# A change to a kernel

A Trainium2 kernel in Tile. Each change is traced through the code before it is run; then its result is given, and at the end why.

## The inputs

From the reference program:

~~~python
D_MODEL = 1024
BATCH = 1
SEQ = 1024
DEPTH = 1
DEC_BATCH = 8
DEC_SEQ = 1
PAST_LEN = 8192
PAGE_SIZE = 128
LRU_WIDTH = D_MODEL
LRU_BLOCKS = 16
LRU_BLOCK = LRU_WIDTH // LRU_BLOCKS
CONV_W = 4
LRU_C = 8.0
N_HEADS = 16
N_KV = 4
HEAD_DIM = D_MODEL // N_HEADS
GROUP = N_HEADS // N_KV
WINDOW = 128
Q_W = N_HEADS * HEAD_DIM
KV_W = N_KV * HEAD_DIM
N_MEM = 256
N_XHEADS = 4
XHEAD_DIM = D_MODEL // N_XHEADS
XW = N_XHEADS * XHEAD_DIM
N_BRANCH = 3
D_FF = -(-8 * D_MODEL // (3 * 256)) * 256
LN_EPS = 1e-5
ALPHA = (2 * DEPTH) ** 0.25
BETA = (8 * DEPTH) ** -0.25
COL_WIDTHS = (LRU_WIDTH, LRU_WIDTH, Q_W, KV_W, KV_W, XW, N_BRANCH * D_MODEL)
SPLIT_IDX = [int(c) for c in np.cumsum(COL_WIDTHS)[:-1]]
IN_COLS = int(sum(COL_WIDTHS))
kernel_name = "hybrid_rglru_swa_memxattn_decode_step"
_drawn_inputs = setup_inputs
def setup_inputs(seed: int = 0) -> dict:
    key = jax.random.key(seed)
    ks = iter(jax.random.split(key, 40))
    nrm = lambda shape, s=1.0: jax.random.normal(next(ks), shape, jnp.float32) * s
    L = DEPTH
    a_init = jax.random.uniform(next(ks), (L, LRU_WIDTH), jnp.float32, 0.9, 0.999)
    return {
        "x_prompt": nrm((BATCH, SEQ, D_MODEL)),
        "x_sample": nrm((DEC_BATCH, DEC_SEQ, D_MODEL)),
        "state_conv": nrm((L, DEC_BATCH, CONV_W - 1, LRU_WIDTH)),
        "state_h": nrm((L, DEC_BATCH, LRU_WIDTH)),
        "cache_win_k": nrm((L, DEC_BATCH, WINDOW, N_KV, HEAD_DIM)),
        "cache_win_v": nrm((L, DEC_BATCH, WINDOW, N_KV, HEAD_DIM)),
        "cache_mem_k": nrm((L, DEC_BATCH, N_MEM, N_XHEADS, XHEAD_DIM)),
        "cache_mem_v": nrm((L, DEC_BATCH, N_MEM, N_XHEADS, XHEAD_DIM)),
        "mem_prompt": nrm((BATCH, N_MEM, D_MODEL)),
        "w_mem_kv": nrm((L, D_MODEL, 2 * XW), D_MODEL ** -0.5),
        "w_in": nrm((L, D_MODEL, IN_COLS), D_MODEL ** -0.5),
        "b_gates": nrm((L, N_BRANCH, D_MODEL), 0.02),
        "conv_w": nrm((L, CONV_W, LRU_WIDTH), CONV_W ** -0.5),
        "conv_b": nrm((L, LRU_WIDTH), 0.02),
        "lru_wa": nrm((L, LRU_BLOCKS, LRU_BLOCK, LRU_BLOCK), LRU_BLOCK ** -0.5),
        "lru_ba": nrm((L, LRU_WIDTH), 0.02),
        "lru_wx": nrm((L, LRU_BLOCKS, LRU_BLOCK, LRU_BLOCK), LRU_BLOCK ** -0.5),
        "lru_bx": nrm((L, LRU_WIDTH), 0.02),
        "lru_lambda": jnp.log(a_init) - jnp.log1p(-a_init),
        "sinks": nrm((L, N_HEADS), 0.5),
        "w_branch": nrm((L, N_BRANCH, D_MODEL, D_MODEL), D_MODEL ** -0.5),
        "w_out": nrm((L, D_MODEL, D_MODEL), BETA * D_MODEL ** -0.5),
        "ln1_g": 1.0 + nrm((L, D_MODEL), 0.02),
        "ln1_b": nrm((L, D_MODEL), 0.02),
        "w_gate_up": nrm((L, D_MODEL, 2 * D_FF), D_MODEL ** -0.5),
        "w_down": nrm((L, D_FF, D_MODEL), BETA * D_FF ** -0.5),
        "ln2_g": 1.0 + nrm((L, D_MODEL), 0.02),
        "ln2_b": nrm((L, D_MODEL), 0.02),
    }
def setup_inputs(seed=0):
    import zlib
    import numpy as np
    out = dict(_drawn_inputs(seed))
    spreads = {}
    factors = {'b_gates': 37.608,
     'lru_ba': 8.0,
     'lru_bx': 7.369,
     'sinks': 30.685,
     'ln1_g': 2.716,
     'ln1_b': 2.797,
     'ln2_g': 7.88,
     'ln2_b': 8.752}
    for name, (base, spread) in spreads.items():
        noise = np.random.default_rng([zlib.crc32(name.encode()), seed]).standard_normal(out[name].shape)
        drawn = base * np.exp(spread * noise) if base else spread * noise
        out[name] = __import__('jax').numpy.asarray(drawn.astype(out[name].dtype))
    for name, factor in factors.items():
        out[name] = (out[name] * factor).astype(out[name].dtype)
    return out
~~~

## The kernel

This version passes the check below. Parts that the changes do not touch are left out, as marked.

~~~python
import math
from collections import deque
from contextlib import ExitStack
from functools import partial
from itertools import chain
import concourse.bass as bass
import concourse.tile as tile
from concourse import mybir
F32 = mybir.dt.float32
F32R = mybir.dt.float32r
AF = mybir.ActivationFunctionType
ALU = mybir.AluOpType
AX = mybir.AxisListType
PSUM = bass.MemoryType.PSUM
DRAM = bass.MemoryType.DRAM
P = 128
D = 1024
KT = D // P
TP = 1024
NB = 8
T = TP + NB
CH = ((0, 384), (384, 384), (768, 264))
# ... lines 23 to 32 stand in the diff
QS = 272
UNITS = (
    ("xq", 0), ("lru", 0), ("gate", 0), ("xq", 1), ("lru", 1), ("gate", 1), ("xq", 2), ("lru", 2), ("gate", 2),
    ("xq", 3), ("lru", 3), ("gate", 3), ("k", 0), ("lru", 4), ("v", 0), ("q", 0), ("lru", 5), ("gate", 4),
# ... lines 37 to 42 stand in the diff
NEG = -1.0e30
GELU_C = math.sqrt(2.0 / math.pi)
GELU_A = math.sqrt(0.044715)
V_BG, V_CW, V_CB, V_BA, V_BX, V_LAM = 0, 24, 56, 64, 72, 80
V_G1, V_B1, V_G2, V_B2, V_SNK, V_SNKD, V_EPS, V_N = 88, 96, 104, 112, 120, 136, 137, 138
class Builder:
    def __init__(self, ctx, tc, io):
        self.nc = tc.nc
        self.tc = tc
        self.io = io
        self.ctx = ctx
    def slot(self, kind, c, name, which, n=None):
        tag = f"{kind}{c}"
        return self.slots[which].tile([P, n or CH[c][1]], F32R, tag=tag, name=name, bufs=8)
    def bank(self, tag, name):
        return self.psum.tile([P, 512], F32, tag=tag, name=name, bufs=BANKS[tag])
    def split(self, hi, lo, src):
        ins = self.nc.scalar.copy(hi, src).ins
        self.nc.vector.tensor_sub(lo, src, hi.bitcast(F32))
        return ins
    def split_scaled(self, hi, lo, src, scale):
        nc = self.nc
        nc.scalar.mul(hi, src, scale)
        nc.vector.scalar_tensor_tensor(lo, src, scale, hi.bitcast(F32), op0=ALU.mult, op1=ALU.subtract)
    def half_raw(self, src, n, name):
        r = self.wpool.tile([P, D // 2], F32, tag="raw", name=name, bufs=6)
        self.last_load = self.nc.sync.dma_start(r[:, :n], src).ins
        return r
# ... lines 71 to 73 left out
    def weights(self, src, n, name):
        out = []
        for e, o in enumerate(range(0, n, D // 2)):
            nh = min(D // 2, n - o)
            raw = self.half_raw(src[:, o:o + nh], nh, f"{name}r{e}_")
            hi, lo = self.half_pair(f"{name}{e}_")
            self.last_split = self.split(hi[:, :nh], lo[:, :nh], raw[:, :nh])
            out += [(hi[:, i:i + P], lo[:, i:i + P]) for i in range(0, nh, P)]
        return out
    def mm3(self, ps, terms, closes=True):
        nc = self.nc
        last = len(terms) - 1
        for i, ((sh, sl), (mh, ml)) in enumerate(terms):
            nc.tensor.matmul(ps, sh, mh, start=i == 0, stop=False)
            nc.tensor.matmul(ps, sh, ml, start=False, stop=False)
            self.last_mm = nc.tensor.matmul(ps, sl, mh, start=False, stop=closes and i == last).ins
    def mm_tile(self, w, act, c, name, tag="mm", nk=KT):
        n = CH[c][1]
        ps = self.bank(tag, name)
        self.mm3(ps[:, :n], [(w[k], act[k][c]) for k in range(nk)])
        return ps[:, :n]
    def load_branch(self, br, c):
        act = self.act.setdefault(br, [[None] * 3 for _ in range(KT)])
        t0, n = CH[c]
        for k in range(KT):
            hi, lo = (self.slot(e, c, f"b{br}{e}{k}_{c}", br == "s") for e in "HL")
            self.nc.sync.dma_start(lo.bitcast(F32), self.scr[br][:, k, t0:t0 + n])
            self.split(hi, lo, lo.bitcast(F32))
            act[k][c] = (hi, lo)
    def setup(self):
        nc, ctx, tc, io = self.nc, self.ctx, self.tc, self.io
        self.cst = ctx.enter_context(tc.tile_pool(name="cst", bufs=1))
        self.psum = ctx.enter_context(tc.tile_pool(name="psum", bufs=1, space=PSUM))
        self.dram = ctx.enter_context(tc.tile_pool(name="scr", bufs=1, space=DRAM))
        self.ident = self.cst.tile([P, P], F32, name="ident")
        self.ones = self.cst.tile([P, P], F32R, name="ones")
# ... lines 110 to 116 stand in the diff
        nc.sync.dma_start(self.ident, io["cst"][:, 0:P])
    def zt(self, name):
        return self.z.tile([P, T], F32, tag="z", name=name, bufs=9)
    def x_quarter(self, kh, th, p):
        t = self.zt(f"x{kh}{th}{p}")
        self.x_loaded = self.nc.sync.dma_start(t, self.io["xQ"][kh, 2 * th + p]).ins
        return t
    def combos(self, load, quarter):
        nc = self.nc
        ts = [[None] * 7, [None] * 7]
        for i in reversed(range(7)):
            for p in range(2):
                ts[p][i] = tuple(self.tp.tile([P, 4, QS], F32R, tag="t", name=f"t{e}{i}_{p}", bufs=28) for e in "hl")
        raw, t = [{}, {}], [{}, {}]
        def keep(i, p, src, sign=1.0):
            hi, lo = (a[:, :, :QN] for a in ts[p][i])
            src = src.rearrange("p (k n) -> p k n", k=4)
            if sign < 0:
                self.split_scaled(hi, lo, src, sign)
            else:
                self.split(hi, lo, src)
        def fetch(*where):
            for p in range(2):
                for kh, th in where:
                    raw[p][kh, th] = self.x_quarter(kh, th, p)
# ... lines 142 to 171 left out
    def fast_load(self, u, src0, src1):
        h = D // 2
        st = {"raw": [[None, None], [None, None]], "u": u}
        def load(*halves):
            for j, e in halves:
                src = (src0, src1)[j]
                st["raw"][j][e] = self.half_raw(src[:, e * h:(e + 1) * h], h, f"ur{u}_{j}{e}")
        st["load"] = load
        return st
    def fast_quarter(self, st, i):
        nc, ((a11, a12), (a21, a22)), u = self.nc, st["raw"], st["u"]
        if i in (1, 2, 4, 5):
            src = self.w1.tile([P, D // 2], F32, tag="sum", name=f"us{u}_{i}", bufs=3)
            a, b = {1: (a21, a22), 2: (st.get(1), a11), 4: (a11, a21), 5: (st.get(2), a12)}[i]
            nc.vector.tensor_add(src, a, b)
            st[i] = src
        else:
            src = {0: a11, 3: a12, 6: a22}[i]
        hi, lo = self.half_pair(f"u{u}_{i}")
        self.split(hi, lo, src)
        st["q", i] = hi, lo
    def fast_product(self, st, i, p, ts, ps, opens):
        nc = self.nc
        sh, sl = st["q", i]
        th, tl = ts[p][i]
        mm = partial(nc.tensor.matmul, ps, skip_group_check=not opens)
        for k in range(4):
            w, xh, xl = slice(k * P, (k + 1) * P), th[:, k, :QN], tl[:, k, :QN]
# ... lines 200 to 202 left out
    def fast_step(self, st, i, ts, finish):
        nc, u = self.nc, st["u"]
        cols = lambda th, p: slice(HT * th + QN * p, HT * th + QN * (p + 1))
        small = lambda tag, p: self.w1.tile([P, QN], F32, tag=tag, name=f"{tag}{u}_{p}", bufs=2)
# ... lines 207 to 224 left out
                nc.vector.tensor_add(st["za"][:, cols(0, p)], c, st["s", 0, p])
            elif i == 4:
                nc.vector.scalar_tensor_tensor(st["zb"][:, cols(1, p)], b, -1.0, st["s", 1, p], op0=ALU.mult,
                                               op1=ALU.subtract)
            elif i == 5:
                nc.vector.tensor_add(st["za"][:, cols(1, p)], d, st["s", 2, p])
# ... lines 231 to 240 left out
        nc, io, tc = self.nc, self.io, self.tc
# ... lines 242 to 246 left out
        self.side, self.pumped = (deque(), deque()), 0
        n = len(UNITS)
        finish = [Finish(self, kind, j) for kind, j in UNITS]
        st = {}
        def load(u):
            a, b = finish[u].rows
            st[u] = self.fast_load(u, io["win"][a], io["win"][b])
            if u:
                st[u]["load"]((0, 0), (0, 1), (1, 0), (1, 1))
# ... lines 256 to 262 left out
        todo = [(u, i) for u in range(n) for i in range(7)]
        ahead = 3
# ... lines 265 to 280 left out
        hi = self.zt(f"hi_{name}{m}")
        zp, hp = z[:, :TP], hi[:, :TP]
        nc.scalar.mul(hp.bitcast(F32R), zp, scale)
        nc.vector.scalar_tensor_tensor(zp.bitcast(F32R), zp, scale, hp, op0=ALU.mult, op1=ALU.subtract)
# ... lines 285 to 287 left out
        nc, io = self.nc, self.io
# ... lines 289 to 308 left out
        nc, io = self.nc, self.io
# ... lines 310 to 317 left out
        nc, io = self.nc, self.io
# ... lines 319 to 341 left out
        for tt, ps in enumerate(pv):
# ... lines 343 to 407 left out
        last = None
# ... lines 409 to 422 left out
    def win_load(self, kv):
        nc, ph = self.nc, self.ph
        rows = lambda i: slice((i % 2) * 64, (i % 2) * 64 + 64)
# ... lines 426 to 431 left out
            st = ph.tile([P, TP], F32R, tag="st", name=f"st{kv}_{g}", bufs=6)
# ... lines 433 to 438 left out
    def win_scores(self, kv, ops, b):
        nc = self.nc
        nk = 2 if b else 1
        n = nk * P
        k0 = max(b - 1, 0) * P
        msk = self.mask[:, 256 - n:]
        ks, q, _ = ops
        snk = self.nsnk[:, 4 * kv:4 * kv + 4]
        st = self.sm.tile([P, 12], F32, tag="bst", name=f"bst{kv}_{b}", bufs=4)
        p = self.ph.tile([P, 4, 257], F32, tag="p", name=f"bp{kv}_{b}", bufs=3)
        pg = [p[:, g, :n] for g in range(4)]
# ... lines 450 to 472 left out
    def win_values(self, kv, ops, b, pg):
        nc = self.nc
        nk, vs = len(range(max(b - 1, 0), b + 1)), ops[2]
# ... lines 476 to 486 left out
        for i in range(2):
            ob = self.ph.tile([64, 256], F32, tag="ob", name=f"bob{kv}_{b}_{i}", bufs=4)
            o = ov[:, i * 256:(i + 1) * 256]
            nc.scalar.copy(ob, o[64:128, :])
            nc.vector.tensor_add(ob, o[0:64, :], ob)
            dst = self.scr["s"][:, 2 * kv + i, b * P:(b + 1) * P].rearrange("(e d) t -> d e t", e=2)
            nc.sync.dma_start(dst, ob.rearrange("p (e t) -> p e t", e=2))
    def windows(self, fill):
        self.mask = self.ph.tile([P, 256], F32, tag="mask", name="mask", bufs=1)
        self.nc.sync.dma_start(self.mask, self.io["cst"][:, P:P + 256])
        nxt, last = self.win_load(0), None
        fill(2)
        for kv in range(4):
            ops = nxt
            for b in range(8):
                pg = self.win_scores(kv, ops, b)
                if last:
                    fill(1)
                    self.win_values(*last)
                last = kv, ops, b, pg
                if b == 4 and kv < 3:
                    nxt = self.win_load(kv + 1)
        fill(1)
        self.win_values(*last)
    def product(self, step, br, m, c, wb, gate):
        nc = self.nc
# ... lines 513 to 528 stand in the diff
        ops = {}
        for m, c in order:
            if m == 0 and (c or br != "s"):
                self.load_branch(br, c)
            if c == 0:
                gate = self.gp.tile([P, T], F32, tag="gate", name=f"gt{br}{m}", bufs=2)
                nc.sync.dma_start(gate, self.scr["g"][:, 8 * n_ + m, :])
                ops[m] = self.weights(self.io["wbr"][8 * n_ + m], D, f"wb{br}{m}"), gate
            self.product(step, br, m, c, *ops[m])
            yield
    def lru_consts(self):
        nc = self.nc
        lam = self.vec[:, V_LAM:V_LAM + KT]
# ... lines 542 to 544 left out
        e, z, z2, acc, t = (w[:, 24 + 8 * i:32 + 8 * i] for i in range(5))
        self.nsnk = self.cst.tile([P, 16], F32, name="nsnk")
        nc.vector.tensor_scalar_mul(self.nsnk, self.vec[:, V_SNK:V_SNK + 16], -1.0)
        self.hbg = self.cst.tile([P, 24], F32, name="hbg")
        nc.vector.tensor_scalar_mul(self.hbg, self.vec[:, V_BG:V_BG + 24], 0.5)
        nc.vector.tensor_scalar_mul(self.hba, self.vec[:, V_BA:V_BA + 8], 0.5)
        nc.vector.tensor_scalar_mul(self.hbx, self.vec[:, V_BX:V_BX + 8], 0.5)
        nc.vector.scalar_tensor_tensor(t, lam, -1.0, lam, op0=ALU.mult, op1=ALU.max)
        nc.scalar.activation(e, t, AF.Exp, scale=-1.0)
# ... lines 554 to 563 left out
        nc.vector.scalar_tensor_tensor(t, acc, 2.0, t, op0=ALU.mult, op1=ALU.add)
# ... lines 565 to 567 left out
    def lru_setup(self):
        self.scv = self.cst.tile([P, KT, 3, NB], F32, name="scv")
        self.scvo = self.cst.tile([P, KT, 3, NB], F32, name="scvo")
        self.sh = self.cst.tile([P, KT, NB], F32, name="sh")
# ... lines 572 to 578 left out
        nc, io = self.nc, self.io
# ... lines 580 to 583 left out
    def lru(self, m, xr, yr):
        nc, io, vec = self.nc, self.io, self.vec
# ... lines 586 to 591 left out
        nc.scalar.activation(xc, xr, AF.Identity, bias=col(V_CB), scale=cw[3])
# ... lines 593 to 601 left out
        wgh, wgl = (self.z.tile([P, 256], F32R, tag=f"wg{e}", name=f"wg{e}{m}", bufs=1) for e in "hl")
        self.split(wgh, wgl, wr)
        a, ti = self.zt(f"tr{m}"), self.zt(f"ti{m}")
        for c, (t0, n) in enumerate(THIRDS):
            xch, xcl = (self.z.tile([P, n], F32R, tag=f"xc{e}", name=f"xc{e}{m}_{c}", bufs=1) for e in "hl")
# ... lines 607 to 615 left out
        th = self.zt(f"th{m}")
        nc.scalar.activation(th, a, AF.Tanh, bias=sp2, scale=sp2)
        yield
        nc.scalar.activation(a, a, AF.Exp, bias=sp4n, scale=sp4n)
        yield
        sq = self.zt(f"sq{m}")
        nc.scalar.activation(sq, th, AF.Sqrt)
        stt(th, a, 1.0, th, op0=ALU.add, op1=ALU.mult)
        yield
        stt(sq, a, 1.0, sq, op0=ALU.add, op1=ALU.mult)
        nc.gpsimd.tensor_scalar(a, th, -1.0, 1.0, op0=ALU.mult, op1=ALU.add)
        yield
        stt(ti, ti, 0.5, sq, op0=ALU.mult, op1=ALU.mult)
# ... lines 629 to 636 left out
        nc.scalar.activation(g, yr, AF.Square, scale=GELU_A)
        yield
        stt(g, g, 1.0, yr, op0=ALU.add, op1=ALU.mult)
        nc.scalar.activation(g, g, AF.Tanh, scale=GELU_C)
# ... lines 641 to 643 left out
        stt(g, sq, 0.5, g, op0=ALU.mult, op1=ALU.mult)
# ... lines 645 to 647 left out
        rows = self.sm.tile([NB, 256], F32, tag="drow", name=f"drow_{name}{m0}", bufs=1)
        ps = self.bank("o", f"drt_{name}{m0}")
# ... lines 650 to 654 left out
        nc, io, ph = self.nc, self.io, self.dp
# ... lines 656 to 671 left out
        ps = self.bank("o", f"dct{h}")
# ... lines 673 to 675 left out
        st = self.sm.tile([P, 8], F32, tag="cst", name=f"dcst{h}", bufs=4)
# ... lines 677 to 708 left out
        nc, io, dp = self.nc, self.io, self.dp
        krow = dp.tile([NB, 256], F32, tag="krow", name="krow", bufs=1)
        ps = self.bank("mm", "dkt")
# ... lines 712 to 732 left out
    def dec_win_softmax(self):
        nc, dp = self.nc, self.dp
        ps = self.bank("mm", "dst")
        nc.tensor.transpose(ps[:, :P], self.dec_sc, self.ident)
        pr = dp.tile([P, P], F32, tag="dsp", name="dsp", bufs=1)
        st = self.sm.tile([P, 8], F32, tag="cst", name="dsst", bufs=4)
        snk = self.vec[:, V_SNKD:V_SNKD + 1]
# ... lines 740 to 742 left out
        nc.scalar.activation(pr, ps[:, :P], AF.Exp, bias=st[:, 0:1], scale=1.0, accum_out=st[:, 1:2])
        nc.scalar.activation(st[:, 2:3], snk, AF.Exp, bias=st[:, 0:1], scale=1.0)
# ... lines 745 to 747 left out
        ps = self.bank("mm", "dpt")
        nc.tensor.transpose(ps[:, :P], pr, self.ident)
        nc.scalar.copy(self.dec_sc, ps[:, :P])
    def dec_win_values(self):
        nc, io, dp = self.nc, self.io, self.dp
        out = self.bank("mm", "dso")[:, :P]
        for b in range(NB):
            vv = dp.tile([P, 256], F32, tag="dk", name=f"dsv{b}", bufs=2)
            nc.sync.dma_start(vv, io["cwv"][b])
            nc.sync.dma_start(vv[0:1, :], self.vd[b:b + 1, :])
            for j in range(2):
                o = slice(b * 16 + 8 * j, b * 16 + 8 * j + 8)
                nc.tensor.matmul(out[:, o], vv[:, j * P:(j + 1) * P], self.dec_sc[:, o], start=True, stop=True)
# ... lines 761 to 812 stand in the diff
        for m in range(KT):
            nc.vector.scalar_tensor_tensor(r[m], r[m], self.vec[:, gcol + m:gcol + m + 1], rs, op0=ALU.mult,
                                           op1=ALU.mult)
            emit(m, r[m])
    def norm_step(self):
        if self.norm is not None:
            with self.tc.issue_after(self.last_mm):
                next(self.norm, None)
# ... lines 821 to 835 stand in the diff
            if m == 1:
                nc.vector.tensor_add(s1, r[0], r[1])
            elif m:
                nc.vector.tensor_add(s1, s1, r[m])
            if m:
                nc.gpsimd.tensor_add(s2, s2, sq)
        for m in range(KT):
            ps = product(m, last=m < LATE)
            if m in NORM_AT:
                self.norm_step()
# ... lines 846 to 854 stand in the diff
                with self.tc.issue_after(self.last_mm):
                    c0 = self.bank("o", "c0")[:, :n]
# ... lines 857 to 863 stand in the diff
        nc.tensor.matmul(e1, ones, s1, start=True, stop=False)
# ... lines 865 to 871 stand in the diff
        nc.scalar.activation(rs, rs, AF.Sqrt, bias=self.vec[:, V_EPS:V_EPS + 1])
        for m in range(KT):
            (nc.vector if m < 3 else nc.gpsimd).tensor_sub(r[m], r[m], mu)
        nc.vector.reciprocal(rs, rs)
        self.norm_step()
# ... lines 877 to 980 stand in the diff
        self.wpool = self.ctx.enter_context(pool("wpool"))
# ... lines 982 to 993 stand in the diff
                        next(jobs, None)
                with pool("ph1") as self.ph, pool("dp2") as self.dp:
# ... lines 996 to 1010 stand in the diff
        base, step = {"xq": (28, 1), "q": (16, 1), "k": (24, 1), "v": (26, 1), "gate": (36, 1), "lru": (0, 8)}[kind]
        first = base + (j if kind == "lru" else 2 * j)
        self.rows = first, first + step
    def late(self, dst, ps):
        nc, b = self.b.nc, self.b
        if self.kind == "gate":
            m = 2 * self.j + 1
            nc.scalar.activation(dst, ps, AF.Tanh, bias=b.hbg[:, m:m + 1], scale=-0.5)
        else:
            nc.scalar.mul(dst, ps, -1.0)
    def done(self, za, zb):
        nc, b, io, j = self.b.nc, self.b, self.b.io, self.j
        if self.kind == "gate":
            for z, m in ((za, 2 * j), (zb[:, HT:], 2 * j + 1)):
                nc.scalar.activation(z, z, AF.Tanh, bias=b.hbg[:, m:m + 1], scale=0.5)
            for e, z in enumerate((za, zb)):
                nc.sync.dma_start(b.scr["g"][:, 2 * j + e, :], z)
        elif self.kind == "lru":
            b.side[0].append(b.lru(j, za, zb))
        elif self.kind == "v":
            b.side[0].append(b.v_rows((za, zb)))
        else:
            scale = {"xq": 1.0 / 16.0, "q": 0.125, "k": 1.0}[self.kind]
            sign = -1.0 if self.kind == "q" else 1.0
# ... lines 1035 to 1054 left out
def _pack(i):
# ... lines 1056 to 1062 left out
    def cols(v):
# ... lines 1064 to 1074 left out
    o["wbr"] = np.concatenate([mtiles(f["w_branch"][0, n]) for n in range(3)], axis=0)
    o["wout"] = mtiles(f["w_out"][0])
    o["wgu"] = mtiles(f["w_gate_up"][0])
    o["wdn"] = mtiles(f["w_down"][0])
# ... lines 1079 to 1113 left out
    return tuple(np.ascontiguousarray(a) for a in outs)
def _program():
    import concourse.bacc as bacc
    nc = bacc.Bacc("TRN2", target_bir_lowering=False, num_devices=1, dynamic_dma_scratch_size=1024)
    io = {n: nc.dram_tensor(n, s, F32, kind="ExternalInput").ap() for n, s in _INS.items()}
    io.update({n: nc.dram_tensor(n, s, F32, kind="ExternalOutput").ap() for n, s in _OUTS.items()})
# ... lines 1120 to 1128 left out
~~~

## The check

Each version is built for the chip and then run in the instruction-level simulator with its race detector on. The run must end, and the outputs must be finite and agree with the reference within bounds. A version can fail by a data race, a semaphore race, a deadlock, NaN or inf, wrong values, a read of memory that it has not written, or a refusal by the build. The simulator fills memory that was never written with NaN and refuses most reads of bytes that still belong to an earlier tile. Tile gives a tile its slot at its first write; tiles of one tag take their slots in the order in which the code first writes them, while other ready work may be reordered; a deadlock over slots is found when the kernel is built. The race detector takes semaphore waits and drains, with what follows from them, as order. Queue order serves between TensorE's matmuls and transposes, except in the row-tile case below; on another engine it does not order a compute instruction's write after an earlier compute instruction's read, whatever the distance. It also counts as data races, when nothing orders them, two engines on one PSUM bank and 32-partition quadrant, reads included; two matmuls from different row tiles of one tiling mode into one bank and quadrant; and two Pool instructions in which different Q7 cores both read or both write the same 16 partitions, the cores being counted from each operand's start partition. A wait on an engine's compute instruction covers its earlier compute instructions. Most reads of SBUF or PSUM bytes last written under another tensor's name are refused, padding included.

## Change 1, to the kernel above

~~~diff
--- before.py
+++ after.py
@@ -23,10 +23,9 @@
 NM = 256
 NF = 22
 DEC_AT = (1, 2, 4)
-FPARTS = ((0, 8), (8, 7), (15, 7))
+FIRST = 6
 NORM_AT = (0, 3)
 LATE = 4
-LAST_CH = ((0, 0, 384), (1, 0, 384), (2, 0, 264))
 BANKS = {"mm": 3, "s": 2, "t": 2, "o": 1}
 HT = T // 2
 QN = T // 4
@@ -37,6 +36,8 @@
     ("q", 1), ("lru", 6), ("gate", 5), ("q", 2), ("lru", 7), ("gate", 6), ("q", 3), ("gate", 7), ("gate", 8),
     ("gate", 9), ("gate", 10), ("gate", 11),
 )
+GROUPS = 2
+ENTRIES = ((0, (0,)), (1, (0,)), (0, (1,)), (1, (1,))) + tuple((f, (0, 1)) for f in range(2, NF))
 THIRDS = ((0, 344), (344, 344), (688, 344))
 ALPHA = 2.0 ** 0.25
 LN_EPS = 1e-5
@@ -110,7 +111,7 @@
         self.vec = self.cst.tile([P, V_N], F32, name="vec")
         nc.vector.memset(self.ones.bitcast(F32), 1.0 / D)
         self.shift = self.cst.tile([P, P], F32R, name="shift")
-        nc.vector.memset(self.shift.bitcast(F32), -2.0 / 256)
+        nc.vector.memset(self.shift.bitcast(F32), -1.0 / 256)
     def load_consts(self):
         nc, io = self.nc, self.io
         nc.sync.dma_start(self.vec, io["vec"])
@@ -513,16 +514,17 @@
         t0, n = CH[c]
         ps = self.mm_tile(wb, self.act[br], c, f"br{br}{m}_{c}")
         t = gate[:, t0:t0 + n]
-        dst = self.M[m][:, t0:t0 + n]
-        if step == 0:
-            nc.vector.scalar_tensor_tensor(dst, t, 1.0, ps, op0=ALU.add, op1=ALU.mult)
-            return
-        nc.vector.scalar_tensor_tensor(t, t, 1.0, ps, op0=ALU.add, op1=ALU.mult)
-        nc.vector.tensor_add(dst, dst, t)
-        if step == 2:
-            hi, lo = (self.slot(e, c, f"m{e}{m}_{c}", 0) for e in "HL")
-            self.split(hi, lo, dst)
-            self.merged[m][c] = (hi, lo)
+        if step:
+            nc.vector.scalar_tensor_tensor(t, t, 1.0, ps, op0=ALU.add, op1=ALU.mult)
+        for g in range(GROUPS):
+            a, b = max(t0, g * HT), min(t0 + n, (g + 1) * HT)
+            if a >= b:
+                continue
+            dst = self.H[g][:, m, a - g * HT:b - g * HT]
+            if step:
+                nc.vector.tensor_add(dst, dst, gate[:, a:b])
+            else:
+                nc.vector.scalar_tensor_tensor(dst, gate[:, a:b], 1.0, ps[:, a - t0:b - t0], op0=ALU.add, op1=ALU.mult)
     def branch(self, step, br):
         nc, n_ = self.nc, "asc".index(br)
         order = [(m, c) for c in range(3) for m in range(2)] + [(m, c) for m in range(2, KT) for c in range(3)]
@@ -761,52 +763,108 @@
         res = dp.tile([P, KT, NB], F32, tag="dout", name="dout", bufs=1)
         self.dec_heads(res, out.rearrange("p (b j e g) -> p b j e g", b=NB, j=2, e=2), False)
         nc.sync.dma_start(self.scr["s"][:, :, TP:T], res)
-    def resident(self, src, nk, name, which):
-        nc = self.nc
-        raws = [self.half_raw(src[:, o:min(o + 512, nk * P)], min(512, nk * P - o), f"{name}r{o}")
-                for o in range(0, nk * P, 512)]
+    def wide(self, name):
+        return self.arena.tile([P, HT], F32R, tag="u", name=name, bufs=56)
+    def temp(self, name):
+        return self.late.tile([P, HT], F32, tag="w", name=name, bufs=7)
+    def fetched(self, name):
+        return self.late.tile([P, HT], F32, tag="x", name=name, bufs=2)
+    def load_rows(self, src, name):
+        hi, lo = self.wide(f"{name}h"), self.wide(f"{name}l")
+        self.nc.sync.dma_start(lo.bitcast(F32), src)
+        self.split(hi, lo, lo.bitcast(F32))
+        return hi, lo
+    def streamed(self, src, nk, acts, pss):
+        nc = self.nc
+        for k0 in range(0, nk, 4):
+            n = min(4, nk - k0)
+            w = self.weights(src[:, k0 * P:(k0 + n) * P], n * P, f"sw{self.seq()}_")
+            for c, ps in enumerate(pss):
+                for j, (sh, sl) in enumerate(w):
+                    k = k0 + j
+                    mh, ml = acts[k][c]
+                    nc.tensor.matmul(ps, sh, mh, start=k == 0, stop=False)
+                    nc.tensor.matmul(ps, sh, ml, start=False, stop=False)
+                    self.last_mm = nc.tensor.matmul(ps, sl, mh, start=False, stop=self.closes and k == nk - 1).ins
+    def seq(self):
+        self.count += 1
+        return self.count
+    def pieces(self, pair):
+        return [tuple(a[:, c * QN:(c + 1) * QN] for a in pair) for c in range(2)]
+    def branch_group(self, g):
+        nc, io = self.nc, self.io
+        cols = slice(g * HT, (g + 1) * HT)
+        acts = [self.pieces(self.load_rows(self.scr["s"][:, k, cols], f"bs{g}_{k}")) for k in range(KT)]
+        merged = []
+        for m in range(KT):
+            gate = self.fetched(f"gts{g}_{m}")
+            nc.sync.dma_start(gate, self.scr["g"][:, 8 + m, cols])
+            pss = [self.bank("mm", f"brs{g}_{m}_{c}")[:, :QN] for c in range(2)]
+            self.streamed(io["wbr"][8 + m], KT, acts, pss)
+            if m in NORM_AT:
+                self.norm_step()
+            for c, ps in enumerate(pss):
+                t = gate[:, c * QN:(c + 1) * QN]
+                nc.vector.scalar_tensor_tensor(t, t, 1.0, ps, op0=ALU.add, op1=ALU.mult)
+            dst = self.H[g][:, m, :]
+            (nc.gpsimd if m < 6 else nc.vector).tensor_add(dst, dst, gate)
+            hi, lo = self.wide(f"mh{g}_{m}"), self.wide(f"ml{g}_{m}")
+            self.split(hi, lo, dst)
+            merged.append(self.pieces((hi, lo)))
+        return merged
+    def out_group(self, g, merged, between):
+        nc, io = self.nc, self.io
+        cols = slice(g * HT, (g + 1) * HT)
+        rs = [self.H[g][:, m, :] for m in range(KT)]
+        s1 = self.temp(f"o1s{g}")
+        for m in range(KT):
+            xr = self.fetched(f"xres{g}_{m}")
+            nc.sync.dma_start(xr, io["xT"][:, m, cols])
+            nc.scalar.mul(xr, xr, ALPHA)
+            pss = [self.bank("mm", f"op{g}_{m}_{c}")[:, :QN] for c in range(2)]
+            self.streamed(io["wout"][m], KT, merged, pss)
+            for c, ps in enumerate(pss):
+                o = slice(c * QN, (c + 1) * QN)
+                nc.vector.scalar_tensor_tensor(rs[m][:, o], ps, 0.5, xr[:, o], op0=ALU.mult, op1=ALU.add)
+            self.add_up(s1, rs, m, nc.gpsimd if m < 6 else nc.vector)
+            between(m)
+        def emit(m, v):
+            nc.scalar.activation(v, v, AF.Identity, bias=self.vec[:, V_B1 + m:V_B1 + m + 1])
+        self.norm_start(self.layer_norm(rs, s1, V_G1, emit, f"n1{g}"))
+    def add_up(self, s1, rs, m, eng):
+        if m == 1:
+            eng.tensor_add(s1, rs[0], rs[1])
+        elif m > 1:
+            eng.tensor_add(s1, s1, rs[m])
+    def col_mean(self, s, n, name):
+        nc = self.nc
+        hi, lo = (self.late.tile([P, HT], F32R, tag=f"l{e}", name=f"{name}{e}", bufs=1)[:, :n] for e in "hl")
+        self.split(hi, lo, s)
         out = []
-        for c in range(3):
-            k0, k1 = 3 * c, min(3 * c + 3, nk)
-            n = (k1 - k0) * P
-            hi, lo = (self.slot(e, c, f"{name}{e}{c}", which, n) for e in "HL")
-            for e, raw in enumerate(raws):
-                a, b = max(k0, 4 * e), min(k1, 4 * e + 4)
-                if a < b:
-                    o = slice((a - k0) * P, (b - k0) * P)
-                    self.split(hi[:, o], lo[:, o], raw[:, (a - 4 * e) * P:(b - 4 * e) * P])
-            out += [(hi[:, i * P:(i + 1) * P], lo[:, i * P:(i + 1) * P]) for i in range(k1 - k0)]
+        for c in range(0, n, QN):
+            ps = self.bank("ot"[c // QN], f"{name}p{c}")[:, :QN]
+            nc.tensor.matmul(ps, self.ones, hi[:, c:c + QN], start=True, stop=False)
+            nc.tensor.matmul(ps, self.ones, lo[:, c:c + QN], start=False, stop=True)
+            out.append((slice(c, c + QN), ps))
         return out
-    def mm_res(self, w, act, c, name, tag="mm"):
-        n = CH[c][1]
-        ps = self.bank(tag, name)
-        self.mm3(ps[:, :n], [(w[k], act[k][c]) for k in range(len(w))])
-        return ps[:, :n]
-    def col_mean(self, s, n, name):
-        nc = self.nc
-        hi = self.ph.tile([P, 384], F32R, tag="lh", name=f"{name}h", bufs=1)[:, :n]
-        lo = self.ph.tile([P, 384], F32R, tag="ll", name=f"{name}l", bufs=1)[:, :n]
-        self.split(hi, lo, s)
-        ps = self.bank("o", f"{name}p")[:, :n]
-        nc.tensor.matmul(ps, self.ones, hi, start=True, stop=False)
-        nc.tensor.matmul(ps, self.ones, lo, start=False, stop=True)
-        return ps
-    def layer_norm(self, c, r, s1, gcol, emit, name, late=False):
-        nc, ph = self.nc, self.ph
+    def layer_norm(self, r, s1, gcol, emit, name, late=False):
+        nc = self.nc
         n = r[0].shape[1]
         yield
-        mu = self.col_mean(s1, n, f"{name}mu{c}")
-        s2 = ph.tile([P, 384], F32, tag="s2", name=f"{name}s2{c}", bufs=1)[:, :n]
+        mu = self.temp(f"{name}mu")[:, :n]
+        for o, ps in self.col_mean(s1, n, f"{name}m"):
+            nc.scalar.copy(mu[:, o], ps)
+        s2 = self.temp(f"{name}s2")[:, :n]
         for m in range(KT):
             nc.vector.tensor_sub(r[m], r[m], mu)
-            sq = s2 if m == 0 else ph.tile([P, 384], F32, tag="sq", name=f"{name}sq{c}_{m}", bufs=2)[:, :n]
+            sq = s2 if m == 0 else self.temp(f"{name}sq{m}")[:, :n]
             nc.scalar.activation(sq, r[m], AF.Square)
             if m:
                 nc.vector.tensor_add(s2, s2, sq)
         yield
-        var = self.col_mean(s2, n, f"{name}va{c}")
-        rs = ph.tile([P, 384], F32, tag="rs", name=f"{name}rs{c}", bufs=1)[:, :n]
-        nc.scalar.activation(rs, var, AF.Sqrt, bias=self.vec[:, V_EPS:V_EPS + 1])
+        rs = self.temp(f"{name}rs")[:, :n]
+        for o, ps in self.col_mean(s2, n, f"{name}v"):
+            nc.scalar.activation(rs[:, o], ps, AF.Sqrt, bias=self.vec[:, V_EPS:V_EPS + 1])
         if late:
             yield
         nc.vector.reciprocal(rs, rs)
@@ -821,15 +879,183 @@
     def norm_start(self, norm):
         self.norm = norm
         next(norm)
+    def h_combos(self, p):
+        nc = self.nc
+        out = self.ht[p] = [[] for _ in range(7)]
+        x = lambda kh, th, j: self.H[p][:, 4 * kh + 2 * j:4 * kh + 2 * j + 2, th * QN:(th + 1) * QN]
+        t3 = lambda t: t.rearrange("p (k n) -> p k n", k=2)
+        def keep(i, src, sign=1.0):
+            hi, lo = (self.wide(f"h{e}{p}_{i}_{len(out[i])}") for e in "hl")
+            (self.split if sign > 0 else partial(self.split_scaled, scale=sign))(t3(hi), t3(lo), src)
+            out[i].append((hi, lo))
+        def combine(op, name, a, b, eng):
+            t = t3(self.temp(f"{name}{p}"))
+            eng.tensor_tensor(t, a, b, op)
+            return t
+        t2 = [None] * 2
+        d = [None] * 2
+        for j in range(2):
+            keep(0, x(0, 0, j))
+        for j in range(2):
+            keep(1, combine(ALU.subtract, f"t1{j}", x(0, 0, j), x(0, 1, j), nc.gpsimd))
+            yield
+        for j in range(2):
+            d[j] = combine(ALU.subtract, f"t3{j}", x(1, 1, j), x(0, 1, j), nc.vector)
+            t2[j] = combine(ALU.add, f"t2{j}", d[j], x(0, 0, j), nc.vector)
+            keep(2, t2[j], -1.0)
+            yield
+        for j in range(2):
+            keep(3, x(1, 0, j))
+        yield
+        for j in range(2):
+            keep(4, d[j])
+        yield
+        for j in range(2):
+            keep(5, x(1, 1, j))
+        yield
+        for j in range(2):
+            keep(6, combine(ALU.subtract, f"t4{j}", t2[j], x(1, 0, j), nc.gpsimd))
+    def ffn_step(self, st, i, ps_of, names):
+        nc, f = self.nc, st["u"]
+        small = lambda tag, p: self.late.tile([P, QN], F32, tag=tag, name=f"{tag}{names}_{p}", bufs=2)
+        lo_, hi_ = slice(0, QN), slice(QN, HT)
+        for p in ps_of:
+            if i == 0:
+                st["b", p] = self.bank("mm", f"fb{names}_{p}")[:, :QN]
+            elif i == 1:
+                st["d", p] = self.bank("t", f"fd{names}_{p}")[:, :QN]
+            elif i == 3:
+                st["c", p] = self.bank("s", f"fc{names}_{p}")[:, :QN]
+                st["za", p] = self.temp(f"fza{names}_{p}")
+            b, c, d = st.get(("b", p)), st.get(("c", p)), st.get(("d", p))
+            ps = {0: b, 1: d, 2: b, 3: c, 4: b, 5: d, 6: b}[i]
+            opens = i in (0, 1, 3)
+            sh, sl = st["q", i]
+            mm = partial(nc.tensor.matmul, ps, skip_group_check=not opens)
+            for k in range(4):
+                w, o = slice(k * P, (k + 1) * P), slice((k % 2) * QN, (k % 2 + 1) * QN)
+                xh, xl = (a[:, o] for a in self.ht[p][i][k // 2])
+                mm(sh[:, w], xh, start=opens and k == 0, stop=False)
+                mm(sh[:, w], xl, start=False, stop=False)
+                self.last_mm = mm(sl[:, w], xh, start=False, stop=k == 3).ins
+            za = st.get(("za", p))
+            if i in (0, 1, 2):
+                st["s", i, p] = small(("p1s", "p5s", "u2s")[i], p)
+                if i == 1:
+                    nc.scalar.mul(st["s", i, p], ps, 0.5)
+                else:
+                    nc.scalar.copy(st["s", i, p], ps)
+            elif i == 3:
+                nc.vector.tensor_add(za[:, lo_], c, st["s", 0, p])
+            elif i == 4:
+                st["zb", p] = small("zb", p)
+                nc.vector.scalar_tensor_tensor(st["zb", p], b, -0.5, st["s", 1, p], op0=ALU.mult, op1=ALU.subtract)
+            elif i == 5:
+                nc.vector.tensor_add(za[:, hi_], d, st["s", 2, p])
+                t = st["t", p] = self.temp(f"ft{names}_{p}")
+                nc.scalar.activation(t, za, AF.Tanh, scale=0.5)
+                nc.vector.scalar_tensor_tensor(t, t, 1.0, za, op0=ALU.add, op1=ALU.mult)
+                nc.vector.tensor_mul(t[:, hi_], t[:, hi_], st["zb", p])
+            else:
+                t = st["t", p]
+                nc.vector.scalar_tensor_tensor(t[:, lo_], b, -0.5, t[:, lo_], op0=ALU.mult, op1=ALU.mult)
+                nc.sync.dma_start(self.scr["f"][:, f, p * HT:(p + 1) * HT], t)
+    def gate_up(self):
+        io = self.io
+        n = len(ENTRIES)
+        st = {}
+        def load(e):
+            f = ENTRIES[e][0]
+            st[e] = self.fast_load(f, io["wgu"][f], io["wgu"][NF + f])
+            st[e]["load"]((0, 0), (0, 1), (1, 0), (1, 1))
+        load(0)
+        todo = [(e, i) for e in range(n) for i in range(7)]
+        ahead = 3
+        for v, j in todo[:ahead]:
+            self.fast_quarter(st[v], j)
+        rows = [[None] * 2 for _ in range(NF)]
+        wanted = deque((k, g) for g in range(2) for k in range(FIRST))
+        for k, (e, i) in enumerate(todo):
+            if i == 1 and e + 1 < n:
+                load(e + 1)
+            if k + ahead < len(todo):
+                v, j = todo[k + ahead]
+                self.fast_quarter(st[v], j)
+            self.ffn_step(st[e], i, ENTRIES[e][1], str(e))
+            if e == 0 and i in NORM_AT:
+                self.norm_step()
+            if (e, i) == (0, 4):
+                for _ in self.h_combos(1):
+                    pass
+            if e == n - 1 and i < 6:
+                for _ in range(2):
+                    r, g = wanted.popleft()
+                    rows[r][g] = self.down_rows(r, g)
+            if i == 6:
+                del st[e]
+        return rows
+    def down_rows(self, f, g):
+        return self.pieces(self.load_rows(self.scr["f"][:, f, g * HT:(g + 1) * HT], f"fg{f}_{g}"))
+    def down(self, rows):
+        nc, io = self.nc, self.io
+        self.norm = None
+        def accumulate(m, f0, f1, quarters, first, tag):
+            pss = [self.bank(tag[c % len(tag)], f"d{f0}_{m}_{q}")[:, :QN] for c, q in enumerate(quarters)]
+            acts = [[rows[f][q // 2][q % 2] for q in quarters] for f in range(f0, f1)]
+            self.streamed(io["wdn"][m][:, f0 * P:f1 * P], f1 - f0, acts, pss)
+            for q, ps in zip(quarters, pss):
+                a = self.H[q // 2][:, m, (q % 2) * QN:(q % 2 + 1) * QN]
+                if first:
+                    nc.vector.scalar_tensor_tensor(a, a, ALPHA, ps, op0=ALU.mult, op1=ALU.add)
+                else:
+                    nc.vector.tensor_add(a, a, ps)
+        pending = deque((f, g) for g in range(2) for f in range(FIRST, NF))
+        def fetch(n):
+            for _ in range(n):
+                if pending:
+                    f, g = pending.popleft()
+                    rows[f][g] = self.down_rows(f, g)
+        for m in range(KT):
+            fetch(2)
+            accumulate(m, 0, FIRST, (0, 1, 2, 3), True, ("mm", "s"))
+        s1 = self.temp("o2s0")
+        rs = [self.H[0][:, m, :] for m in range(KT)]
+        def emitter(t0, n):
+            def emit(m, v, scale=1.0):
+                nc.scalar.activation(v, v, AF.Identity, bias=self.vec[:, V_B2 + m:V_B2 + m + 1], scale=scale)
+                nc.sync.dma_start(io["o_y"][:, m, t0:t0 + n], v)
+            return emit
+        for m in range(KT):
+            fetch(2)
+            accumulate(m, FIRST, NF, (0, 1), False, ("mm", "s"))
+            self.add_up(s1, rs, m, nc.gpsimd if m < 6 else nc.vector)
+        fetch(len(pending))
+        self.norm_start(self.layer_norm(rs, s1, V_G2, emitter(0, HT), "n20"))
+        rs = [self.H[1][:, m, :QN] for m in range(KT)]
+        s1 = self.temp("o2s1")[:, :QN]
+        for m in range(KT):
+            accumulate(m, FIRST, NF, (2,), False, (("mm", "s")[m % 2],))
+            if m in NORM_AT:
+                self.norm_step()
+            self.add_up(s1, rs, m, nc.vector)
+        self.norm_start(self.layer_norm(rs, s1, V_G2, emitter(HT, QN), "n21", True))
+        rs = [self.H[1][:, m, QN:] for m in range(KT)]
+        def product(m, last=True):
+            ps = self.bank(("mm", "s")[m % 2], f"dl{m}")[:, :QN]
+            self.closes = last
+            self.streamed(io["wdn"][m][:, FIRST * P:], NF - FIRST, [[rows[f][1][1]] for f in range(FIRST, NF)], [ps])
+            self.closes = True
+            return ps
+        self.last_layer_norm(QN, rs, product, V_G2, emitter(HT + QN, QN))
     def last_layer_norm(self, n, r, product, gcol, emit):
-        nc, ph = self.nc, self.ph
+        nc = self.nc
         ones = self.ones.bitcast(F32)
-        tile_ = lambda tag, name, bufs, dt=F32: ph.tile([P, 384], dt, tag=tag, name=name, bufs=bufs)[:, :n]
-        s1, s2 = tile_("s1", "ls1", 1), tile_("s2", "ls2", 1)
-        hi, lo = (ph.tile([P, n], F32R, tag=f"c0{e}", name=f"c0{e}", bufs=1) for e in "hl")
+        tile_ = lambda name: self.temp(name)[:, :n]
+        s1, s2 = tile_("ls1"), tile_("ls2")
+        hi, lo = (self.late.tile([P, n], F32R, tag=f"l{e}", name=f"c0{e}", bufs=1) for e in "hl")
         e1, e2 = self.bank("t", "le1")[:, :n], self.bank("t", "le2")[:, :n]
         def account(m):
-            sq = s2 if m == 0 else tile_("sq", f"lsq{m}", 2)
+            sq = s2 if m == 0 else tile_(f"lsq{m}")
             nc.scalar.activation(sq, r[m], AF.Square)
             if m == 7:
                 return sq
@@ -846,9 +1072,9 @@
             if m >= LATE:
                 nc.tensor.matmul(ps, self.shift, hi, start=False, stop=False)
                 nc.tensor.matmul(ps, self.shift, lo, start=False, stop=True)
-            nc.vector.scalar_tensor_tensor(r[m], ps, 0.5, r[m], op0=ALU.mult, op1=ALU.add)
+            nc.vector.tensor_add(r[m], ps, r[m])
             if m == 1:
-                s = tile_("xres", "lc0", 3)
+                s = tile_("lc0")
                 nc.vector.tensor_add(s, r[0], r[1])
                 self.split(hi, lo, s)
             elif m == LATE - 1:
@@ -857,7 +1083,7 @@
                     nc.tensor.matmul(c0, self.shift, hi, start=True, stop=False)
                     nc.tensor.matmul(c0, self.shift, lo, start=False, stop=True)
                 for k in range(LATE):
-                    nc.vector.scalar_tensor_tensor(r[k], c0, 0.5, r[k], op0=ALU.mult, op1=ALU.add)
+                    nc.vector.tensor_add(r[k], c0, r[k])
                     account(k)
             elif m >= LATE:
                 sq = account(m)
@@ -865,7 +1091,7 @@
         nc.tensor.matmul(e2, ones, s2, start=True, stop=False)
         nc.tensor.matmul(e1, ones, r[7], start=False, stop=True)
         nc.tensor.matmul(e2, ones, sq, start=False, stop=True)
-        mu, rs = tile_("xres", "lmu", 3), tile_("gt", "lrs", 3)
+        mu, rs = tile_("lmu"), tile_("lrs")
         nc.scalar.activation(rs, e1, AF.Square)
         nc.scalar.copy(mu, e1)
         nc.vector.tensor_sub(rs, e2, rs)
@@ -877,104 +1103,12 @@
         for m in range(KT):
             nc.vector.tensor_mul(r[m], r[m], rs)
             emit(m, r[m], self.vec[:, gcol + m:gcol + m + 1])
-    def out_proj(self, merged):
-        nc, io, ph = self.nc, self.io, self.ph
-        self.accs = [self.acc.tile([P, T], F32, tag="acc", name=f"acc{m}", bufs=8) for m in range(KT)]
-        h = [[None] * 3 for _ in range(KT)]
-        self.norm = None
-        w = [None] * KT
-        for c, (t0, n) in enumerate(CH):
-            s1 = ph.tile([P, 384], F32, tag="s1", name=f"o1s{c}", bufs=1)[:, :n]
-            rs = []
-            for m in range(KT):
-                if c == 0:
-                    w[m] = self.resident(io["wout"][m], KT, f"wo{m}", 1)
-                ps = self.mm_res(w[m], merged, c, f"op{m}_{c}", tag=("mm", "s")[m % 2])
-                if m in NORM_AT:
-                    self.norm_step()
-                xr = ph.tile([P, 384], F32, tag="xres", name=f"xres{m}_{c}", bufs=3)[:, :n]
-                nc.sync.dma_start(xr, io["xT"][:, m, t0:t0 + n])
-                nc.scalar.mul(xr, xr, ALPHA)
-                r = self.accs[m][:, t0:t0 + n]
-                nc.vector.scalar_tensor_tensor(r, ps, 0.5, xr, op0=ALU.mult, op1=ALU.add)
-                if m == 1:
-                    nc.vector.tensor_add(s1, rs[0], r)
-                elif m > 1:
-                    nc.vector.tensor_add(s1, s1, r)
-                rs.append(r)
-            def emit(m, v, c=c):
-                bias = self.vec[:, V_B1 + m:V_B1 + m + 1]
-                hi, lo = (self.slot(e, c, f"h{e}{m}_{c}", 0) for e in "HL")
-                nc.scalar.activation(hi, v, AF.Identity, bias=bias)
-                nc.vector.scalar_tensor_tensor(lo, v, bias, hi.bitcast(F32), op0=ALU.add, op1=ALU.subtract)
-                nc.gpsimd.tensor_scalar(v, v, bias, ALPHA, op0=ALU.add, op1=ALU.mult)
-                h[m][c] = (hi, lo)
-            self.norm_start(self.layer_norm(c, rs, s1, V_G1, emit, "n1"))
-        return h
-    def ffn(self, h):
-        nc, io, ph = self.nc, self.io, self.ph
-        def gate_up(f, c, wg, wu, j):
-            t0, n = CH[c]
-            pg = self.mm_tile(wg, h, c, f"fg{f}_{c}", tag=("s", "t")[c % 2])
-            self.norm_step()
-            t = ph.tile([P, 384], F32, tag="gt", name=f"ft{f}_{c}", bufs=3)[:, :n]
-            nc.scalar.activation(t, pg, AF.Tanh, scale=0.5)
-            nc.vector.scalar_tensor_tensor(t, t, 1.0, pg, op0=ALU.add, op1=ALU.mult)
-            pu = self.mm_tile(wu, h, c, f"fu{f}_{c}")
-            nc.vector.tensor_mul(t, t, pu)
-            hi, lo = (self.slot(e, c, f"g{e}{f}_{c}", 1) for e in "HL")
-            self.split(hi, lo, t)
-            g[j][c] = (hi, lo)
-        for p, (f0, nf) in enumerate(FPARTS):
-            g = [[None] * 3 for _ in range(nf)]
-            todo = []
-            for j in range(nf):
-                f = f0 + j
-                wg = self.weights(io["wgu"][f], D, f"wfg{f}")
-                wu = self.weights(io["wgu"][NF + f], D, f"wfu{f}")
-                for c in range(3):
-                    gate_up(f, c, wg, wu, j)
-            if p < 2:
-                for m in range(KT):
-                    w = self.weights(io["wdn"][m][:, f0 * P:(f0 + nf) * P], nf * P, f"wd{p}_{m}")
-                    for c, (t0, n) in enumerate(CH):
-                        ps = self.mm_tile(w, g, c, f"d{p}_{m}_{c}", nk=nf)
-                        a = self.accs[m][:, t0:t0 + n]
-                        nc.vector.scalar_tensor_tensor(a, ps, 0.5, a, op0=ALU.mult, op1=ALU.add)
-        w, self.norm = [None] * KT, None
-        for i, (c, off, n) in enumerate(LAST_CH):
-            t0 = CH[c][0] + off
-            rs = [self.accs[m][:, t0:t0 + n] for m in range(KT)]
-            gi = [(hi[:, off:off + n], lo[:, off:off + n]) for hi, lo in (g[k][c] for k in range(nf))]
-            def product(m, last=True, i=i, n=n, gi=gi):
-                ps = self.bank(("mm", "s")[m % 2], f"dl{m}_{i}")[:, :n]
-                self.mm3(ps, [(w[m][k], gi[k]) for k in range(nf)], last)
-                return ps
-            def emit(m, v, scale=1.0, t0=t0, n=n):
-                nc.scalar.activation(v, v, AF.Identity, bias=self.vec[:, V_B2 + m:V_B2 + m + 1], scale=scale)
-                nc.sync.dma_start(io["o_y"][:, m, t0:t0 + n], v)
-            if i == len(LAST_CH) - 1:
-                self.last_layer_norm(n, rs, product, V_G2, emit)
-                break
-            s1 = ph.tile([P, 384], F32, tag="s1", name=f"o2s{i}", bufs=1)[:, :n]
-            for m, r in enumerate(rs):
-                if i == 0:
-                    w[m] = self.resident(io["wdn"][m][:, f0 * P:(f0 + nf) * P], nf, f"wdl{m}", 0)
-                ps = product(m)
-                if m in NORM_AT:
-                    self.norm_step()
-                nc.vector.scalar_tensor_tensor(r, ps, 0.5, r, op0=ALU.mult, op1=ALU.add)
-                if m == 1:
-                    nc.vector.tensor_add(s1, rs[0], r)
-                elif m > 1:
-                    nc.vector.tensor_add(s1, s1, r)
-            self.norm_start(self.layer_norm(i, rs, s1, V_G2, emit, "n2", i == len(LAST_CH) - 2))
     def build(self):
         nc, tc, io = self.nc, self.tc, self.io
         self.setup()
         self.sm = self.ctx.enter_context(tc.tile_pool(name="sm", bufs=4))
         shapes = {"c": [P, KT, T], "s": [P, KT, T], "a": [P, KT, T], "g": [P, 24, T], "xq": [P, KT, 2, TP],
-                  "q": [P, KT, 2, TP], "k": [P, 2, 2, TP], "v": [P, 8, 512]}
+                  "q": [P, KT, 2, TP], "k": [P, 2, 2, TP], "v": [P, 8, 512], "f": [P, NF, T]}
         self.scr = {b: self.dram.tile(n, F32, name=f"scr_{b}") for b, n in shapes.items()}
         self.cdec = self.cst.tile([P, KT, NB], F32, name="cdec")
         pool = lambda name, side="left": tc.tile_pool(name=name, bufs=1, side=side, reuse_waits="tile")
@@ -982,12 +1116,12 @@
         self.ctx.enter_context(pool("edge", "right")).tile([P, 8], F32, name="edge")
         with pool("tp", "right") as self.tp, pool("w1") as self.w1, pool("z") as self.z, pool("dp1") as self.dp:
             self.project()
-        self.act, self.merged = {}, [[None] * 3 for _ in range(KT)]
-        with pool("acc") as self.acc, pool("slots0", "right") as slots0:
-            self.slots = [slots0]
-            self.M = [self.acc.tile([P, T], F32, tag="acc", name=f"M{m}", bufs=8) for m in range(KT)]
-            with ExitStack() as gp:
-                self.gp = gp.enter_context(pool("gp"))
+        self.act = {}
+        self.count, self.closes, self.norm = 0, True, None
+        with pool("acc") as acc:
+            self.H = [acc.tile([P, KT, HT], F32, name=f"H{g}") for g in range(GROUPS)]
+            with pool("slots0", "right") as slots0, pool("gp") as self.gp:
+                self.slots = [slots0]
                 jobs = chain(self.branch(0, "a"), self.branch(1, "c"))
                 def fill(n):
                     for _ in range(n):
@@ -996,15 +1130,19 @@
                     self.mem_attention(fill)
                 with pool("ph2") as self.ph:
                     self.windows(fill)
-                with ExitStack() as late:
-                    self.slots.append(late.enter_context(pool("slots1", "right")))
-                    self.load_branch("s", 0)
-                    fill(4)
-                    for _ in self.branch(2, "s"):
-                        pass
-                    gp.close()
-                    with pool("ph5") as self.ph:
-                        self.ffn(self.out_proj(self.merged))
+                for _ in jobs:
+                    pass
+            with pool("late") as self.late, pool("arena", "right") as self.arena:
+                self.w1 = self.late
+                self.ht = [None, None]
+                merged = self.branch_group(0)
+                self.out_group(0, merged, lambda m: None)
+                merged = self.branch_group(1)
+                combos = self.h_combos(0)
+                self.out_group(1, merged, lambda m: next(combos, None))
+                for _ in combos:
+                    pass
+                self.down(self.gate_up())
 class Finish:
     def __init__(self, b, kind, j):
         self.b, self.kind, self.j = b, kind, j
~~~

### Trace

1. The diff by hunk.
- Constants: `FPARTS` and `LAST_CH` go; `FIRST = 6`, `GROUPS = 2` and `ENTRIES` (24 entries) arrive.
- `shift` becomes -1/256.
- `product` accumulates into `H[g]`, shape [P, 8, 516].
- `resident` and `mm_res` give way to tags "u" (56), "w" (7) and "x" (2), plus `streamed`, `branch_group`, `out_group` and `col_mean` on banks "o" and "t".
- New: `h_combos`, `ffn_step`, `gate_up`, `down`; DRAM scratch "f".
- `last_layer_norm` takes its tiles from "w", except its hi/lo pair, which goes under tag `l{e}`, and loses the 0.5.
- `build` opens pools "late" and "arena" and drains `jobs`.

2. `product`. CH[1] covers 384..768: g=0 gets 384..516 and g=1 gets 516..768, written at H[1] columns 0..252. CH[2] writes 252..516. Step 0 covers both tiles before step 1 adds to them.

3. Space, bytes per partition. A 516-float row is 2064, taken as padded to 2080.
- arena: 56×2080 = 116480.
- H: 2×16512 = 33024.
- late: w 14560, x 4160, lh and ll 4160, sum 6144, four small tags 8×1056 = 8448; total 37472.
- raw: 12288.
- The sum is 199264 of 229376−1024 = 228352, leaving 29088.

`half_pair`, `cst` and part of `sm` are left out, so the total cannot be formed. The removed layout held acc 33024 plus two slot pools of 66048, 165120 before `ph5`; the new one holds 186976, against that figure plus `ph5`.

4. Slots of "u", 56.
- `branch_group(0)` holds 16 acts and 16 merged.
- `branch_group(1)` adds 32 while merged(0) is freed by the matmuls of `out_group(0)`.
- `h_combos(0)` takes 7×2×2 = 28 beside merged(1), 16: 44 in all.
- At (0,4) `h_combos(1)` takes 28 more: exactly 56, merged(1) having been read out.
- In entry 23, `down_rows` needs slots freed by `ht[p][i]`. Step i frees 8 tiles after its matmuls, and each step asks for 4 after `ffn_step`. Rows 0..5 were stored to "f" by entries 0..7.
- In `down`, 24 tiles are live. The first loop fetches 16 pairs and reaches 56 at m=7.
- The second loop's fetches reuse the 24 tiles freed by first-loop matmuls: 12 pairs, m=0..5. At m=6 and m=7 four more pairs are written, but g=0 rows 6..21 are read by `accumulate` through m=7, and 32+24 = 56 are live.

5. Is m=6 a cycle? `pending` holds 32 pairs: 16 of g=0, then 16 of g=1. The fetches at m=6 need a slot released only after the matmuls of m=7. Those matmuls need `weights`, whose tags "raw" and those of `half_pair` do not depend on "u" slots, and other ready work may be reordered around a write still awaiting a slot. No later "u" write is needed by m=6 or m=7. The four fetches can therefore be deferred until m=7 ends; g=1 rows are first read in the "n21" loop. This stalls and does not cycle.

6. Slots of "w", 7, around `h_combos`. With p=1: t10 and t11 are freed by their splits. t30, t20, t31 and t21 stay until keep(4) and keep(6). Entry 0 holds za from i=3, freed at i=5, which needs only `ht[0]`. "n11" has finished: s1, mu, s2, sq and rs are freed. t40 makes 6 and t41 makes 7 at worst. For p=0, o1s1 plus four kept tiles plus t4 fit likewise. In two-group entries za and t per p make 4.

7. Order of norm and combos. `out_group(0)` starts "n10"; `branch_group(1)` steps it at m=0 and m=3, and the second step emits. `h_combos(0)` first runs inside `out_group(1)`, after that. "n11" steps at (0,0) and (0,3), and the combos follow at (0,4). H holds h with its bias, and `down` scales it by ALPHA on `first`.

8. PSUM banks in `ffn_step`.
- b: "mm", 2 of 3. d: "t", 2 of 2. c: "s", 2 of 2.
- In entry 0, `col_mean` at i=0 takes "o" and one "t", freed by the copy into mu. d then takes one "t", and at i=3 `col_mean` takes the other.
- Each group opens with `start=True` in its own tile; the reads between steps are tile dependencies.

9. Banks in `down`. The first loop takes mm, s, mm, s. `streamed` advances all four groups per weight half: k0=0 with n=4, then k0=4 with n=2, and two "s" slots suffice. In `last_layer_norm`, e1 and e2 ("t") are first written after the loop. The late step of "n21" at m=3 uses "o" only, since n=258 gives one chunk, and its Sqrt frees "o" before c0.

10. The algebra of `ffn_step`. With X quarters x(kh,th): gate = a11·x(0,·)+a12·x(1,·) and up = a21·x(0,·)+a22·x(1,·).
- S1=a21+a22, S2=S1+a11, q4=a11+a21, q5=S2+a12. These are sums, where Winograd has S2=S1−A11, S3=A11−A21, S4=A12−S2.
- Write B11=x00, B12=x01, B21=x10, B22=x11.
- za lo = a12·B21 + a11·B11. This is correct.
- za hi = d + s2, with d = S1(B11−B12)+q5·B22 and s2 = a11·B11 − S2(B22−B12+B11).
- The a11 terms give B22+B11−B22+B12−B11 = B12. The a12 term gives B22. The S1 terms give B11−B12+B22−B22+B12−B11 = 0. This is correct.

11. The up halves.
- After i=4, b = s2 + (a11+a21)(B22−B12). a11: B11−B22+B12−B11+B22−B12 = 0. a21: −B11. a22: −(B22−B12+B11).
- zb = −0.5b − 0.5·S1(B11−B12) = 0.5[a21·B12 + a22·B22], the up value of the high half, halved.
- After i=6, b gains a22(B22−B12+B11−B21), so b = −a21·B11 − a22·B21, and −0.5b is the low half, halved.
- t = (tanh(g/2)+1)·g = 2·silu(g), so the stored rows are exact. Dropping the 0.5 in `down` and halving `shift` agree with this.
- `ht[p][i][k//2]` at column (k%2)·258 matches k-tile 4kh+k.

12. In `keep(4, d[j])` and keep(6), d and t2 are still unmodified: `split_scaled` writes only hi and lo.

13. Slots of "w" in `last_layer_norm`. Order of first writes: o2s1, then mu, s2, sq and rs of "n20", finished at m=3 of the next loop.
- m=0: "n21" writes mu, s2 and 7 sq, which cycle.
- m=1: lc0.
- m=3: rs of "n21", live until the final `norm_step`; then ls2, ls1 and lsq.
- End: lrs and lmu. Live are rs, ls1, ls2, lsq7, lmu and lrs: 6 of 7.

Tags "lh" and "ll" have one slot. c0h is written at m=1 and read by the shift matmuls for m=4..7: `nc.tensor.matmul(ps, self.shift, hi, ...)`.

14. Does anything else want "lh" while c0h is live? At m=3, `norm_step` resumes "n21" into `col_mean(s2, ...)`, which writes "n21vh" under tag `l{e}` with `bufs=1`. The passing code kept these apart as `tag=f"c0{e}"` against "lh".
- n21vh cannot be written until c0h is released, after the shift matmuls at m=7.
- Those close ps(7), and c0h also awaits the c0 matmuls in bank "o".
- "o" has one slot, and "n21vp0" is written first in code order, before c0 at `m == LATE - 1`.
- So c0 waits for n21vp0 to be released; n21vp0 waits for n21vh; n21vh waits for c0h's release; c0h's release waits for the c0 matmuls.

With `LATE = 4` and `NORM_AT = (0, 3)`, `norm_step` precedes the c0 block in the same trip m=3, so the cycle is closed.

15. Weighing. The algebra, banks and remaining slots close. Space could not be totalled, so a refusal for space stays possible. The cycle of step 14 between tags "lh" and "o" holds on every schedule and is expected to be found as a slot deadlock at build.

Verdict before the run: it deadlocks (chance of passing: 4 in 100).

### Result

The version deadlocked.

~~~text
DeadlockException: Deadlock detected!
Tile n21vh_25290 (needed by I-25292, InstTensorCopy from kernel.py::61) is waiting for a slot of tag 'lh' of pool 'late' (bufs=1); all of that tag's slots are held by c0h_24946.
If the tiles on a line above must be live at the same time, raise bufs= for their tag or give some of them another tag.
  line 1264, in kernel: nc = _program()
  line 1258, in _program: with tile.TileContext(nc) as tc, ExitStack() as ctx:
~~~

## Trying a fix

Step 14 found this fault. The message's `n21vh_25290`, needed by I-25292, waits on tag `lh`, whose one slot `c0h_24946` holds, while the c0 matmuls that help release `c0h` wait behind `n21vp0` for bank "o". The pair needs slots that `col_mean` never asks for; the spent `zb` pair has them.

~~~diff
--- before.py
+++ after.py
@@ -1053,5 +1053,5 @@
         tile_ = lambda name: self.temp(name)[:, :n]
         s1, s2 = tile_("ls1"), tile_("ls2")
-        hi, lo = (self.late.tile([P, n], F32R, tag=f"l{e}", name=f"c0{e}", bufs=1) for e in "hl")
+        hi, lo = (self.late.tile([P, n], F32R, tag="zb", name=f"c0{e}", bufs=2) for e in "hl")
         e1, e2 = self.bank("t", "le1")[:, :n], self.bank("t", "le2")[:, :n]
         def account(m):
~~~

The two `zb` slots are last used by entry 23 of `ffn_step`, before c0h and c0l, both 258 columns of 4 bytes, are written. `n21vh` then waits only for `n21mh`, which its matmul releases, so bank "o" passes on to c0. No space is added. The tag now mixes F32 and F32R tiles of one size. The chief risk is a race or wrong value elsewhere that the build failure hid. Chance of passing: 77 in 100.

The patched version passed the check.

The run confirms that the slot cycle was the fault and that the build finds room. The patched version was not run on a chip.

The patch cures the fault for the check and keeps the order that the data needs. In "which its matmul releases", the `tensor_sub` in `split` also reads `n21mh`, so it too must finish. The pair gives up its place under "lh" and "ll".

## Why change 1 failed

Tiles that must be live together cannot share a tag with one slot, and Tile first writes the tiles of a tag in code order. The second rule also binds the one-slot PSUM tag "o" and so closes the cycle. The message names only the wait on "lh"; the link through "o" comes from the code.

Before the change, `tag=f"c0{e}"` kept the pair apart from the tiles of `col_mean`; the one-slot mean tiles, the step at m=3 and the `c0` bank were already there.

On a chip. The build stops while the instructions are being ordered, so no program exists and nothing reaches a chip.

The trace in hindsight. Step 14 decided it.

Step 13 is false in "Order of first writes: o2s1, then mu, s2, sq and rs": the step at m=0 writes mu, s2 and sq of "n20" first, `add_up` writes o2s1 at m=1, and rs follows at m=3. Its "then ls2, ls1 and lsq" is also out of order: `account(1)` writes lsq1 before ls1.

Step 6's "which needs only `ht[0]`" is false: i=5 of entry 0 also writes ft, which needs a "w" slot and is first written after t41. That closes no cycle, because the tiles of `h_combos(1)` are released without i=5.

Step 9's "its Sqrt frees "o" before c0" fails in the version traced, where n21vh is never written; with the pair under another tag it holds.

Step 3 rested on left-out lines (`half_pair`, `cst`) and left space open. The patched version adds no tag and no slot and was built, so space suffices. It also keeps the "u" fetches of steps 4 and 5 and the algebra of steps 10 and 11, and it passed the check with them.

To carry over. When a change puts a tile under an existing tag with `bufs=1`, list its first write and last read, and check whether anything in between, a resumed generator included, writes another tile of that tag. If so, follow what the holder's remaining readers wait for, one-slot PSUM tags included.
